# A change to a kernel

A Trainium2 kernel in raw Bass. Each change is traced through the code before it is run; then its result is given, and at the end why.

## The inputs

From the reference program:

~~~python
D_MODEL = 1024
BATCH = 1
SEQ = 512
DEPTH = 1
D_MIX = D_MODEL
ATTN_QK_DIM = 32
ATTN_V_DIM = 2 * ATTN_QK_DIM
N_ATTN_HEADS = (D_MIX // 2) // ATTN_V_DIM
W_ATTN_QK = N_ATTN_HEADS * 2 * ATTN_QK_DIM
W_ATTN = N_ATTN_HEADS * ATTN_V_DIM
ROT_DIM = ATTN_QK_DIM // 4
ROPE_THETA = 500000.0
Q_BLOCK = 128
POS_OFFSET_MAX = 1024
S5_GROUP_CH = 16
S5_STATE = 64
W_S5 = D_MIX - W_ATTN
S5_GROUPS = W_S5 // S5_GROUP_CH
S5_MIN_STEP = 1e-3
S5_MAX_STEP = 1e-1
D_IN_PROJ = 2 * W_ATTN_QK + W_ATTN + W_S5
N_EXPERTS = 32
TOP_K = 4
D_FF = D_MODEL
SWIGLU_ALPHA = 1.702
SWIGLU_LIMIT = 7.0
MOE_BLOCK = 128
RMS_EPS = 1e-6
kernel_name = "hybrid_diffattn_s5_moe_block"
~~~

The reference program's inputs, by name, type and shape:

~~~text
x: float32 [1, 512, 1024]
c: float32 [1, 1024]
positions: int32 [1, 512]
ada_w: float32 [1, 1024, 6144]
ada_b: float32 [1, 6144]
norm1_w: float32 [1, 1024]
w_in: float32 [1, 1024, 2048]
q_norm_w: float32 [1, 32]
k_norm_w: float32 [1, 32]
lambda_q1: float32 [1, 32]
lambda_k1: float32 [1, 32]
lambda_q2: float32 [1, 32]
lambda_k2: float32 [1, 32]
subln_w: float32 [1, 64]
s5_lambda_re: float32 [1, 2, 32, 64]
s5_lambda_im: float32 [1, 2, 32, 64]
s5_log_step: float32 [1, 2, 32]
s5_b_re: float32 [1, 2, 32, 64, 16]
s5_b_im: float32 [1, 2, 32, 64, 16]
s5_cmat_re: float32 [1, 2, 32, 16, 64]
s5_cmat_im: float32 [1, 2, 32, 16, 64]
s5_d: float32 [1, 512]
s5_glu_w: float32 [1, 512, 512]
s5_glu_b: float32 [1, 512]
s5_out_norm_w: float32 [1, 512]
w_out: float32 [1, 1024, 1024]
norm2_w: float32 [1, 1024]
router_w: float32 [1, 1024, 32]
router_b: float32 [1, 32]
mlp1_w: float32 [1, 32, 1024, 2048]
mlp1_b: float32 [1, 32, 2048]
mlp2_w: float32 [1, 32, 1024, 1024]
mlp2_b: float32 [1, 32, 1024]
~~~

## The kernel

This version passes the check below. Parts that the changes do not touch are left out, as marked.

~~~python
import math
from contextlib import ExitStack
import numpy as np
import concourse.bass as bass
from concourse import mybir
F32 = mybir.dt.float32
F32R = mybir.dt.float32r
BF16 = mybir.dt.bfloat16
I32 = mybir.dt.int32
U32 = mybir.dt.uint32
ALU = mybir.AluOpType
ACT = mybir.ActivationFunctionType
AX = mybir.AxisListType
P = 128
KIB = 1024
S, D = 512, 1024
KT = D // P
NT = S // P
HEADS, QK, DV = 8, 32, 64
ROT_HALF = 4
ROPE_THETA = 500000.0
STEPS = 8
POOL_LAGS = (4, 5, 6, 7, 8)
CHUNKS = S // STEPS
GC, NG, NP = 16, 32, 64
DG = 2 * NG
# ... lines 27 to 89 left out
def bc(ap, axis, n, shape):
    return ap.unsqueeze(axis).to_broadcast(shape)
# ... lines 92 to 103 left out
def program(nc, I, out):
    ctx = ExitStack()
    def at(name, kib, shape, dt=F32):
        return nc.alloc_sbuf_tensor_at(name, shape, dt, offset=SBUF0 + int(kib * KIB))
    def sem(name):
        return ctx.enter_context(nc.semaphore(name))
    with ctx:
        K0 = 204.5
        ident = at("ident", K0, [P, P])
# ... lines 113 to 119 left out
        dcol = at("dcol", K0 + 1.8125, [P, NG])
# ... lines 121 to 123 left out
        qk_s = at("qk_small", K0 + 2.0625, [P, 3, 2 * HEADS])
        sq_s = at("sq_small", 204.34375, [P, 32])
        cbc = at("c_bcast", K0 + 2.25, [P, KT, 32])
        rr = at("sum_recip", 204, [P, 2, HEADS, 2])
# ... lines 128 to 133 left out
        BS = at("b_scaled", 48, [P, GC, DG])
        pool_tmp = at("tmp_pool", 52, [P, DG, GC])
# ... lines 136 to 142 left out
        adab = at("ada_b_rows", 60, [P, 2, 512])
# ... lines 144 to 149 left out
        mrow = at("ada_row", 78, [P, 512])
        slab3 = at("ada_slab3", 80, [P, 2, 2048])
        half = [at("ada_half0", 132, [P, 2048]), at("ada_half1", 140, [P, 2048])]
        qm = at("q_masked", 80, [P, 2, 4, 4, P])
        wout = [at("w_out0", 32, [P, 4, D]), at("w_out1", 80, [P, 4, D])]
        outM = at("out_ops", 96, [P, DG, STEPS + 1, GC])
        hT = at("h_T", 132, [P, KT, S])
        uT = at("u_T", 148, [P, 4, S])
        U = at("u_chunks", 148, [P, NG, CHUNKS])
        P2 = at("p2", 156, [P, DG, GC])
# ... lines 160 to 167 stand in the diff
        S2 = at("state_ir", 32, [P, DG, CHUNKS])
        toep = at("toeplitz", 0, [P, NG, P])
        BB = at("b_nat", 172, [DG, 3, NP * GC])
# ... lines 171 to 173 left out
        PW = at("powers", 190, [P, 2, STEPS + 1, DG])
# ... lines 175 to 193 left out
        Yg = at("s5_y", 140, [P, 2, STEPS, 2, 4, GC])
# ... lines 195 to 291 left out
        bank = [ctx.enter_context(nc.psum_tensor(f"bank{i}", [P, 512], F32)) for i in range(8)]
# ... lines 293 to 295 left out
        names = """ident_ready  s5_nat lam_loaded c_loaded ada_b_loaded x_loaded param_loaded
          pe_prep cq_ready bx_ready nat_dup af_ready inraw_ready in_tr in_done outm_ready k_mm k_ev kd_ready kp_half
           qm_ready dve_prep ada_mm ada_row ada_tr ada_col m_rt mod_stored mod_loaded dve act pool   lam_e act_trig
          row_rt x_ready x_tr h_ev u_mm xp_read xp_ready u_ev slab_loaded u_loaded q_mm q_sq q_ss head_rt q_n q_tr q_ev v_ev s_zero s_mm s_ev s_swapped scan_done
          sc_mm sc_max sc_exp a_ready a_tr a_ev pv_mm o_copied o_ss o_n o_tr o_ev
          y_mm y_sq y_cube y_sig y_done y_tr y_ev g_mm g_sig s_act s_sq s5_done
          mixer_w_loaded norm_router_loaded xr_loaded  mix_mm x1_ready x1_stored  m_sq h2_ready h2_stored0 h2_stored1 h2_tr h2_ev
          r_mm lg_ready g_exp route_in part_mm blocks_ready consts2 bias_src bias_ready sel_ready d_ready
          oh_ready idx_mm idx_ready idx_next idx_out xs_loaded idx_sum scat_ready xs_tr x_ev
          w_used g_min g_sg lin_step act_ready act_tr act_ev y2_ev y2_stored
          fin_rows0 fin_rows1 fin_rows2 fin_done fin_stored""".split()
        s = {n: sem(n) for n in names}
        ring_sem = [sem(f"ring_loaded{i}") for i in range(RING)]
# ... lines 309 to 316 left out
        xv = I["x"][0].rearrange("(j i) d -> i j d", i=STEPS)
        ov = out[0].rearrange("(j i) d -> i j d", i=STEPS)
        h2_v = dram["h2_rows"].rearrange("s (j d) -> (s j) d", j=TILES)
# ... lines 320 to 325 stand in the diff
            return ada_v[:, 2 * (n % 4):2 * (n % 4) + 2, 2048 * (n // 4):2048 * (n // 4) + 2048]
        @block.sync
        def _(sp):
# ... lines 329 to 340 left out
            for j in range(4):
                sp.dma_start(adab0[32 * j:32 * j + 32], I["ada_b"][0][512 * j:512 * j + 512].partition_broadcast(32)).then_inc(s["ada_b_loaded"], 16)
            for j in range(2):
                sp.dma_start(n1r[64 + 32 * j:96 + 32 * j], I["norm1_w"][0][512 * j:512 * j + 512].partition_broadcast(32)).then_inc(s["ada_b_loaded"], 16)
            sp.wait_ge(s["ada_mm"], 2)
            w_in_chunk(U_SLOT, 3)
            sp.wait_ge(s["ada_mm"], 3)
# ... lines 348 to 352 left out
            u_v = dram["u_rows"].rearrange("(g c) (i j) -> i c g j", c=GC, i=STEPS)
            for i in range(STEPS):
                sp.dma_start(U[i * GC:(i + 1) * GC], u_v[i]).then_inc(s["u_loaded"], 16)
            sp.wait_ge(s["s_zero"], 2)
            for di in range(2):
                sp.wait_ge(s["s_ev"], 4 * di + 4)
                for k in range(2):
                    sp.dma_start(S2[64 * k:64 * k + 64, di * NG:di * NG + NG],
                                 S1[64 - 64 * k:128 - 64 * k, di * NG:di * NG + NG]).then_inc(s["s_swapped"], 16)
            def late_half(i):
                if i >= 2:
                    sp.wait_ge(s["ada_mm"], 4 + i - 1)
                r, k = 1 + i // KT, i % KT
                sp.dma_start(half[i % 2][:], ada_v[:, k, 2048 * r:2048 * r + 2048]).then_inc(ring_sem[i % 2 + 1], 16)
# ... lines 367 to 369 left out
            for r in range(2):
                for j in range(4):
                    o = 2048 * (r + 1) + 512 * j
                    sp.dma_start(adab[32 * j:32 * j + 32, r], I["ada_b"][0][o:o + 512].partition_broadcast(32)).then_inc(s["ada_b_loaded"], 16)
            sp.wait_ge(s["q_mm"], 12)
            late_half(0)
            late_half(1)
# ... lines 377 to 415 stand in the diff
            sp.wait_ge(s["mod_stored"], 32)
            for t in range(3, NT):
                for k in range(2):
                    sp.dma_start(xr[64 * k:64 * k + 64, t, :], xv[2 * t + k]).then_inc(s["xr_loaded"], 16)
            sp.wait_ge(s["pv_mm"], NT * HEADS)
            for q in range(3):
                sp.dma_start(bsrc[32 * q:32 * q + 32, 0:2048], I["mlp1_b"][0]).then_inc(s["bias_src"], 16)
                sp.dma_start(bsrc[32 * q:32 * q + 32, 2048:3072], I["mlp2_b"][0]).then_inc(s["bias_src"], 16)
            sp.wait_ge(s["o_ev"], NT)
# ... lines 425 to 429 left out
            sp.dma_start(gluw[:], I["s5_glu_w"][0].rearrange("(k p) n -> p k n", p=P)).then_inc(s["norm_router_loaded"], 16)
            sp.dma_start(n2w[:], I["norm2_w"][0].partition_broadcast(P)).then_inc(s["norm_router_loaded"], 16)
            sp.dma_start(rw[:], I["router_w"][0].rearrange("(k p) n -> p k n", p=P)).then_inc(s["norm_router_loaded"], 16)
            sp.dma_start(rb[:], I["router_b"][0].partition_broadcast(P)).then_inc(s["norm_router_loaded"], 16)
            def chunk(n, e=None):
                c = n % CPE
                e = slice(n // CPE, n // CPE + 1) if e is None else bass.ds(e, 1)
# ... lines 437 to 449 left out
            sp.wait_ge(s["mix_mm"], NT)
# ... lines 451 to 460 left out
            sp.wait_ge(s["mix_mm"], 2 * NT)
            sp.wait_ge(s["x1_ready"], NT)
# ... lines 463 to 466 left out
            sp.wait_ge(s["h2_tr"], NT)
            sp.wait_ge(s["h2_ready"], NT)
            sp.wait_ge(s["x1_stored"], 16 * NT)
# ... lines 470 to 502 left out
        def _(pool):
# ... lines 504 to 526 left out
            for i in range(STEPS):
                pool.dma_start(dcol[i * GC:(i + 1) * GC, :], I["s5_d"][0].rearrange("(g c) -> c g", c=GC)).then_inc(s["param_loaded"], 16)
# ... lines 529 to 531 left out
            for k, part in ((0, 0), (1, 1), (2, 0)):
                pool.tensor_copy(CC[:, :, k, :], cnat[:, part]).then_inc(s["nat_dup"], 1)
# ... lines 534 to 545 left out
            pool.memset(S1[:, 0:NG, 0:1], 0.0).then_inc(s["s_zero"], 1)
            pool.memset(S1[:, NG:2 * NG, CHUNKS - 1:CHUNKS], 0.0).then_inc(s["s_zero"], 1)
# ... lines 548 to 565 left out
            pool.tensor_copy(BS[:].rearrange("p c g -> p g c"), P2[:]).then_inc(s["outm_ready"], 1)
# ... lines 567 to 634 left out
            pool.wait_ge(s["mix_mm"], NT)
# ... lines 636 to 667 left out
            pool.wait_ge(s["x1_ready"], NT)
            ch(pool.memset(xs[:], 0.0))
            pool.wait_ge(s["h2_stored0"], 32)
            pool.wait_ge(s["h2_stored1"], 32)
# ... lines 672 to 700 left out
        def _(act):
# ... lines 702 to 723 left out
            for b in range(2):
                act.activation(CP[:].rearrange("p g (h t) -> p t g h", h=2)[:, 4 * b:4 * b + 4],
                               bank[b][:].rearrange("p (t g h) -> p t g h", t=4, h=2), ACT.Identity,
                               scale=sgn[:, 1:2]).then_inc(s["cq_ready"], 1)
                act.activation(CQ[:].rearrange("p g (h t) -> p t g h", h=2)[:, 4 * b:4 * b + 4],
                               bank[2 + b][:].rearrange("p (t g h) -> p t g h", t=4, h=2), ACT.Identity,
                               scale=-1.0).then_inc(s["cq_ready"], 1)
            act.wait_ge(s["pe_prep"], 3)
            for b in range(2):
                act.activation(P2[:, :, 8 * b:8 * b + 8], bank[4 + b][:].rearrange("p (c g) -> p g c", g=DG), ACT.Identity).then_inc(s["bx_ready"], 1)
                act.activation(Q2[:, :, 8 * b:8 * b + 8], bank[6 + b][:].rearrange("p (c g) -> p g c", g=DG), ACT.Identity,
                               scale=sgn[:, 0:1]).then_inc(s["bx_ready"], 1)
            act.wait_ge(s["pe_prep"], 4)
            act.activation(AF[:].rearrange("p a g -> p (a g)"), bank[1][:, 0:4 * DG], ACT.Identity).then_inc(s["af_ready"], 1)
# ... lines 738 to 743 left out
            act.activation(modc[:].rearrange("p (j m) -> p m j", j=4),
                           bank[1][:].rearrange("p (m j x) -> p m j x", m=4, x=32)[:, :, :, 0], ACT.Identity).then_inc(s["ada_col"], 1)
            act.wait_ge(s["ada_col"], 1)
            for k in range(KT):
                act.wait_ge(s["x_tr"], k + 1)
                act.activation(hT[:, k, :], bank[(k + 2) % 8][:], ACT.Identity, scale=modc[:, KT + k:KT + k + 1],
                               bias=modc[:, k:k + 1]).then_inc(s["h_ev"], 1)
            act.wait_ge(s["u_mm"], 1)
            for n in range(4):
                act.activation(uT[:, n, :], bank[2 + n][:], ACT.Identity).then_inc(s["u_ev"], 1)
            def in_out(n):
                act.wait_ge(s["in_tr"], n + 1)
                act.activation(inT[:, 4 * n:4 * n + 4, :].rearrange("p g m -> p (g m)"), bank[2 + n % 4][:], ACT.Identity).then_inc(s["in_done"], 1)
# ... lines 757 to 763 left out
            def qk_out(n):
                act.wait_ge(s["q_tr"], n + 1)
                act.activation(qkT[:, n // 4, :, (n % 4) * P:(n % 4) * P + P],
                               bank[QB[n % 4]][:].rearrange("p (b n) -> p b n", n=P), ACT.Identity).then_inc(s["q_ev"], 1)
            def scan_inputs(n):
                act.wait_ge(s["s_mm"], n + 1)
                o = 1 if n < 4 else 0
                act.activation(S1[:, 8 * n:8 * n + 8, o:o + CHUNKS - 1],
                               bank[2 + n % 4][:].rearrange("p (g j) -> p g j", j=CHUNKS)[:, :, 1 - o:CHUNKS - o],
                               ACT.Identity).then_inc(s["s_ev"], 1)
# ... lines 774 to 781 stand in the diff
                in_out(n)
            qk_rms(2)
            qk_out(0)
# ... lines 785 to 799 left out
            for n in range(8):
                kernels(n)
# ... lines 802 to 806 left out
            for n in range(4):
                act.wait_ge(s["q_mm"], 8 + n + 1)
                act.activation(vv[:, n, :], bank[2 + n][:], ACT.Identity).then_inc(s["v_ev"], 1)
# ... lines 810 to 814 left out
            def o_out(t):
                act.wait_ge(s["o_tr"], t + 1)
                if t == 2:
                    act.wait_ge(s["kp_half"], 32 * STEPS)
                act.activation(cat_a[t][:].rearrange("p k n -> p (k n)"), bank[7][:],
                               ACT.Identity).then_inc(s["o_ev"], 1)
            def probs_out(m):
# ... lines 822 to 824 left out
                act.activation(aT[:, m % 2].rearrange("p k q -> p (k q)"), bank[4][:],
                               ACT.Identity).then_inc(s["a_ev"], 1)
            def q_masked(t, m):
                act.activation(qm[:, t % 2, m], qkT[:, 0, :, t * P:(t + 1) * P], ACT.Identity,
                               scale=strip[:, m:m + 1]).then_inc(s["qm_ready"], 1)
            act.wait_ge(s["ident_ready"], 3)
            act.wait_ge(s["q_ev"], 8)
            for m in range(4):
# ... lines 833 to 840 stand in the diff
                    act.wait_ge(s["sc_max"], 2 * n + c + 1)
                    act.activation(score_bank(n, 1)[:] if c else ee[:, n % 2, :], score_bank(n, c)[:], ACT.Exp, scale=-1.0,
                                   bias=att_s[:, n % 2, c:c + 1],
# ... lines 844 to 853 stand in the diff
                    q_masked(t + 1, h - 1)
            probs_out(NT * HEADS - 2)
            probs_out(NT * HEADS - 1)
            o_out(NT - 2)
            o_root(NT - 1)
            o_out(NT - 1)
# ... lines 860 to 873 left out
            for n in (0, 2, 1, 3):
                act.wait_ge(s["y_tr"], 1 + (0, 2, 1, 3).index(n))
                act.activation(yT[:, n, :], bank[n][:], ACT.Identity).then_inc(s["y_ev"], 1)
# ... lines 877 to 887 left out
            for n in range(4):
                act.activation(cat_s[:, n, :], sT[:, n, :], ACT.Identity, scale=outw[:, n:n + 1]).then_inc(s["s5_done"], 1)
            act.wait_ge(s["g_mm"], 5)
            act.activation(rs[:, 0, :], bank[4][:, 0:NT], ACT.Sqrt, scale=1.0 / 512, bias=sgn[:, 2:3]).then_inc(s["s_sq"], 1)
            def x1_squares(t):
                act.wait_ge(s["x1_ready"], t + 1)
                act.dma_start(dram["x1_rows"][t * P:(t + 1) * P, :], x1[:, t, :]).then_inc(s["x1_stored"], 16)
# ... lines 895 to 898 left out
                act.nop().then_inc(s["m_sq"], 1)
# ... lines 900 to 903 left out
            def h2_out(t):
                act.wait_ge(s["h2_ready"], t + 1)
                act.dma_start(dram["h2_rows"][t * P:(t + 1) * P, :], h2[:, t % 2, :]).then_inc(s[f"h2_stored{t % 2}"], 16)
                act.wait_ge(s["h2_tr"], t + 1)
                for k in range(2):
                    act.activation(h2T[:, 4 * k:4 * k + 4, :].rearrange("p k n -> p (k n)"), bank[4 + k][:],
                                   ACT.Identity).then_inc(s["h2_ev"], 1)
# ... lines 911 to 922 left out
            def x_out(v):
                act.wait_ge(s["xs_tr"], v)
                act.activation(xT[:].rearrange("p k n -> p (k n)"), bank[3][:, 0:ZW], ACT.Identity).then_inc(s["x_ev"], 1)
# ... lines 926 to 928 left out
            def act_out(q, b2):
                act.wait_ge(s["act_tr"], b2 + (q + 1))
                act.activation(actT[:, q].rearrange("p k n -> p (k n)"), bank[4 + q][:, 0:GW], ACT.Identity).then_inc(s["act_ev"], 1)
# ... lines 932 to 945 left out
        def _(dve):
            ch = Chain(dve, s["dve"])
            def tt(o, a, b_, op):
                return dve.tensor_tensor(o, a, b_, op)
# ... lines 950 to 952 left out
            dve.tensor_copy(cbc[:], bc(ccol[:, 2, :], 2, 32, [P, KT, 32])).then_inc(s["dve_prep"], 1)
# ... lines 954 to 1029 left out
            dve.wait_ge(s["ada_mm"], 4)
            dve.wait_ge(s["ada_b_loaded"], 96)
            tt(row0[:], bank[0][:], adab0[:], ALU.add).then_inc(s["ada_row"], 1)
            dve.wait_ge(s["ada_row"], 1)
            dve.scalar_tensor_tensor(row0[64:128], row0[64:128], 1.0, n1r[64:128], ALU.add, ALU.mult).then_inc(s["ada_row"], 1)
# ... lines 1035 to 1045 left out
            TG = t1[:].rearrange("p (g c) -> p g c", c=GC)
            TH = tB[:].rearrange("p (g c) -> p g c", c=GC)
            p2g, q2g = P2, Q2
            inv_v = inT[:].rearrange("p g (i c) -> p g i c", c=GC)
            for i in range(STEPS):
                for di, pwr in ((0, 7 - i), (1, i)):
                    g = slice(di * NG, di * NG + NG)
                    pr, pi = (bc(PW[:, q, pwr, g], 2, GC, [P, NG, GC]) for q in range(2))
# ... lines 1054 to 1058 left out
            lags = [l for l in range(STEPS + 1) if l not in POOL_LAGS]
            def out_lag(l):
                for di, pwr in ((0, l), (1, 8 - l)):
                    g = slice(di * NG, di * NG + NG)
                    pr, pi = (bc(PW[:, q, pwr, g], 2, GC, [P, NG, GC]) for q in range(2))
# ... lines 1064 to 1067 left out
            def qk_norm(n):
                t, w = n % 4, n // 4
                bk = bank[QB[t]]
# ... lines 1071 to 1078 left out
                NGP = 2 * HEADS
                ch(tt(X, bk[:].rearrange("p (g d) -> p g d", d=QK), bc(qk_s[:, 2, :], 2, QK, [P, NGP, QK]), ALU.mult))
                ch(tt(X, X, bc(qkw[:, w, :], 1, NGP, [P, NGP, QK]), ALU.mult))
                cb, sb_ = (bc(cs[:, q, t, :], 1, NGP, [P, NGP, ROT_HALF]) for q in range(2))
# ... lines 1083 to 1086 left out
                ch.free(tt(R[:, 2], b_, cb, ALU.mult))
                ch(tt(R[:, 3], a, sb_, ALU.mult))
                ch.free(tt(a, R[:, 0], R[:, 1], ALU.subtract))
# ... lines 1090 to 1101 stand in the diff
            ch(tt(lamv[:, 4:5], lamv[:, 3:4], lamv[:, 2:3], ALU.subtract))
            ch(dve.tensor_scalar(lamv[:, 5:6], lamv[:, 4:5], -LAMBDA_INIT, None, ALU.add))
            dve.wait_ge(s["lam_e"], 5)
# ... lines 1105 to 1114 left out
            def o_copy(t):
                dve.wait_ge(s["pv_mm"], HEADS * (t + 1))
                bk = bank[6]
                if t:
                    dve.wait_ge(s["o_tr"], t)
                dve.tensor_tensor(o_n[:, 0, :].rearrange("p (h d) -> p h d", d=DV), bk[:].rearrange("p (h d) -> p h d", d=DV),
                                  bc(rr[:, t % 2, :, 0], 2, DV, [P, HEADS, DV]), ALU.mult).then_inc(s["o_copied"], 1)
# ... lines 1122 to 1126 left out
            def o_scale(t):
                dve.wait_ge(s["head_rt"], 2 * NT + t + 1)
                ch(dve.reciprocal(qk_s[:, 2, 0:8], qk_s[:, 1, 0:8]))
                O = o_n[:, 0, :].rearrange("p (h d) -> p h d", d=DV)
                ch(tt(O, O, bc(qk_s[:, 2, 0:8], 2, DV, [P, HEADS, DV]), ALU.mult))
                ch(tt(O, O, bc(subw[:], 1, HEADS, [P, HEADS, DV]), ALU.mult))
# ... lines 1133 to 1138 stand in the diff
                    dve.wait_ge(s["sc_mm"], 2 * (n + 1))
                    for c in range(2):
                        dve.tensor_reduce(att_s[:, n % 2, c:c + 1], score_bank(n, c)[:], AX.X, ALU.min).then_inc(s["sc_max"], 1)
                if n >= 1:
                    m = n - 1
                    dve.wait_ge(s["sc_exp"], 2 * n)
                    rm = rr[:, (m // HEADS) % 2, m % HEADS, :]
                    ch(dve.reciprocal(rm, att_s[:, m % 2, 4:6]))
                    ch(dve.tensor_scalar(att_s[:, m % 2, 6:7], att_s[:, m % 2, 4:5], rm[:, 1:2], lamv[:, 5:6], ALU.mult, ALU.mult))
                    dve.scalar_tensor_tensor(ee[:, m % 2, :], score_bank(m, 1)[:], att_s[:, m % 2, 6:7],
                                             ee[:, m % 2, :], ALU.mult, ALU.add).then_inc(s["a_ready"], 1)
                if n % HEADS == 3 and n > HEADS:
# ... lines 1151 to 1165 stand in the diff
            def y_cubic(n):
                dve.wait_ge(s["y_sq"], n + 1)
                dve.scalar_tensor_tensor(cube[:, n], cube[:, n], 1.0 / GELU_B, bank[n][:], ALU.add, ALU.mult).then_inc(s["y_cube"], 1)
            def y_gelu(n):
                dve.wait_ge(s["y_sig"], n + 1)
                tt(Yg[:, n // 2, :, n % 2].rearrange("p i q c -> p q i c"), bank[n][:].rearrange("p (q i c) -> p q i c", q=4, c=GC),
                   cube[:, n].rearrange("p (q i c) -> p q i c", q=4, c=GC), ALU.mult).then_inc(s["y_done"], 1)
# ... lines 1173 to 1180 left out
            def attn_rows(t):
                dve.wait_ge(s["mix_mm"], t + 1)
                if t == 0:
                    dve.wait_ge(s["mod_loaded"], 16)
                    dve.wait_ge(s["xr_loaded"], 32 * NT)
                    dve.wait_ge(s["y_mm"], 4)
                for k in range(2):
                    cc_ = slice(512 * k, 512 * k + 512)
# ... lines 1189 to 1206 left out
            def order_positions():
# ... lines 1208 to 1217 left out
                dve.tensor_copy(visB[:], bc(tabv[:, 2:2 + PMAX], 2, E, [E, PMAX, E])).then_inc(s["route_in"], 1)
# ... lines 1219 to 1230 left out
            dve.wait_ge(s["norm_router_loaded"], 64)
# ... lines 1232 to 1247 left out
            def mix_rows(t):
                dve.wait_ge(s["mix_mm"], NT + t + 1)
                if t:
                    dve.wait_ge(s["x1_ready"], t)
# ... lines 1252 to 1256 left out
                tt(x1[:, t], x1[:, t], tmpB[:], ALU.add).then_inc(s["x1_ready"], 1)
            def sum_rows(t):
                dve.wait_ge(s["m_sq"], t + 1)
                tt(SQ(t, 2), SQ(t, 0), SQ(t, 1), ALU.add).then_inc(s["row_rt"], 1)
            def norm_rows(t):
                dve.wait_ge(s["m_rt"], t + 1)
                ch(dve.reciprocal(SQ(t, 4), SQ(t, 3)))
                if t >= 2:
                    dve.wait_ge(s[f"h2_stored{t % 2}"], 16 * (t // 2))
                    dve.wait_ge(s["h2_tr"], t - 1)
                ch(dve.scalar_tensor_tensor(h2[:, t % 2], x1[:, t], SQ(t, 4), mod[:, 2], ALU.mult, ALU.mult))
                tt(h2[:, t % 2], h2[:, t % 2], mod[:, 1], ALU.add).then_inc(s["h2_ready"], 1)
# ... lines 1269 to 1302 left out
            dve.tensor_copy(nbB[:], bc(partn[:, 2, :], 2, P, [E, PMAX, P])).then_inc(s["route_in"], 1)
# ... lines 1304 to 1333 left out
            def rows(v):
                dve.wait_ge(s["idx_mm"], v * 2 - 1)
                dve.tensor_copy(rsel[:], bc(bank[6][0:4, 0:BLK], 1, TILES, [4, TILES, BLK])).then_inc(s["idx_sum"], 1)
# ... lines 1337 to 1417 left out
        def _(pe):
            mm, tr = pe.matmul, pe.transpose
            pe.wait_ge(s["ident_ready"], 1)
            pe.wait_ge(s["c_loaded"], 16)
            tr(bank[7][:, 0:KT], crow[:], ident[0:KT, 0:KT]).then_inc(s["pe_prep"], 1)
# ... lines 1423 to 1437 left out
            def ada(n, w, bk):
# ... lines 1439 to 1443 left out
                last.then_inc(s["ada_mm"], 1)
# ... lines 1445 to 1447 left out
            def late_ada(i):
                pe.wait_ge(ring_sem[i % 2 + 1], 32 + 16 * (i // 2 + 1))
                k = i % KT
                for j in range(4):
                    last = mm(bank[7][32 * j:32 * j + 32, :], cbc[:, k, :], half[i % 2][:, 512 * j:512 * j + 512],
                              start=(k == 0), stop=(k == KT - 1))
                last.then_inc(s["ada_mm"], 1)
# ... lines 1455 to 1467 left out
            for q in range(4):
                last = tr(bank[1][:, q * DG:(q + 1) * DG], quad[:, q].rearrange("p a b -> p (a b)"), ident[0:DG, 0:DG])
# ... lines 1470 to 1472 left out
            pe.wait_ge(s["ada_row"], 2)
            pe.wait_ge(s["af_ready"], 1)
            for m in range(4):
                last = tr(bank[1][:, m * P:(m + 1) * P], row0[:, m * P:(m + 1) * P], ident[:])
# ... lines 1477 to 1481 left out
            for k in range(KT):
                pe.wait_ge(s["h_ev"], max(k + 1, 4))
                for n in range(4):
                    last = mm(bank[2 + n][:], ring[:, U_SLOT, k, n * P:(n + 1) * P], hT[:, k, :],
                              start=(k == 0), stop=(k == KT - 1))
            last.then_inc(s["u_mm"], 1)
            def proj(slot, loads, t, bk):
                if t == 0:
                    pe.wait_ge(ring_sem[slot], 16 * loads)
                for k in range(KT):
                    last = mm(bk[:], hT[:, k, t * P:(t + 1) * P], ring[:, slot, k, :], start=(k == 0), stop=(k == KT - 1))
                last.then_inc(s["q_mm"], 1)
            def qk_tr(n):
                bk = bank[QB[n % 4]]
                pe.wait_ge(s["q_n"], n + 1)
                for b in range(4):
                    last = tr(bk[:, b * P:(b + 1) * P], stg[:, n % 2, b * P:(b + 1) * P], ident[:])
                last.then_inc(s["q_tr"], 1)
            def chunk_inputs(n):
                if n >= 4:
                    pe.wait_ge(s["s_ev"], n - 3)
                bk = bank[2 + n % 4]
                for g in range(8):
                    d = 8 * n + g
                    last = mm(bk[:, g * 64:g * 64 + 64], inT[:, d, :], U[:, d % NG, :], start=True, stop=True)
                last.then_inc(s["s_mm"], 1)
            def kernels(n):
                if n == 8:
                    pe.wait_ge(s["v_ev"], 4)
                if n >= 9:
                    pe.wait_ge(s["k_ev"], n)
# ... lines 1513 to 1524 stand in the diff
            pe.wait_ge(s["h_ev"], KT)
            def in_turn(n):
                if n >= 4:
                    pe.wait_ge(s["in_done"], n - 3)
                for g in range(4):
                    last = tr(bank[2 + n % 4][:, g * P:(g + 1) * P], inT[:, 4 * n + g, :], ident[:])
# ... lines 1531 to 1545 left out
            pe.wait_ge(s["u_loaded"], 16 + 16 * STEPS)
# ... lines 1547 to 1560 left out
            for n in range(8):
                kernels(n)
            pe.wait_ge(s["k_ev"], 8)
# ... lines 1564 to 1569 left out
            def scores(n):
                t, h = n // HEADS, n % HEADS
                for c in range(2):
# ... lines 1573 to 1578 left out
                    mm(score_bank(n, c)[:], qm[:, t % 2, g % 4, g // 4, :], qkT[:, 1, g // 4, :],
                       start=True, stop=True).then_inc(s["sc_mm"], 1)
            def values(n):
                t, h = n // HEADS, n % HEADS
# ... lines 1583 to 1585 left out
                for k in range(NT):
                    last = mm(bank[6][:, h * DV:(h + 1) * DV], aT[:, n % 2, k, :], vv[:, k, h * DV:(h + 1) * DV],
                              start=(k == 0), stop=(k == NT - 1))
# ... lines 1589 to 1599 stand in the diff
            for n in range(NT * HEADS + 3):
                if n < NT * HEADS:
                    scores(n)
                if 2 <= n <= NT * HEADS + 1:
# ... lines 1604 to 1606 left out
                        pe.wait_ge(s["a_ev"], m)
                    for k in range(NT):
                        last = tr(bank[4][:, k * P:(k + 1) * P], ee[:, m % 2, k * P:(k + 1) * P], ident[:])
# ... lines 1610 to 1625 stand in the diff
                return bank[p // 4][64 * h:64 * h + 64, (p % 4) * P:(p % 4) * P + P]
            for p in range(16):
                for h in range(2):
                    g = 16 * h + p
                    mm(y_out(p, h), U[:, g, :], toep[:, g, :], start=(p % 4 == 0), stop=False, skip_group_check=True)
            o_tr(NT - 1)
            pe.wait_ge(s["scan_done"], 1)
            for p in range(16):
                for h in range(2):
                    g = 16 * h + p
                    mm(y_out(p, h), S1[:, g, :], outM[:, g, 1:STEPS + 1, :].rearrange("p l c -> p (l c)"),
                       start=False, stop=False, skip_group_check=True)
                for h in range(2):
                    g = 16 * h + p
                    last = mm(y_out(p, h), S1[:, NG + g, :], outM[:, NG + g, 0:STEPS, :].rearrange("p l c -> p (l c)"),
# ... lines 1641 to 1643 left out
            def mix_part(t, part):
                for k in range(2):
                    for c in range(4):
                        last = mm(bank[(0 if part else 4) + 2 * (t % 2) + k][:],
                                  cat_s[:, c, t * P:(t + 1) * P] if part else cat_a[t][:, c, :],
                                  wout[part][:, c, 512 * k:512 * k + 512], start=(c == 0), stop=(c == 3))
                last.then_inc(s["mix_mm"], 1)
            pe.wait_ge(s["o_ev"], NT)
            pe.wait_ge(s["mixer_w_loaded"], 32)
            mix_part(0, 0)
            mix_part(1, 0)
            for n in (0, 2, 1, 3):
# ... lines 1656 to 1663 left out
                for i in range(STEPS):
                    last = tr(bank[n][:, 64 * i:64 * i + 64],
                              Yg[r:r + 64, n % 2, i].rearrange("p b q c -> p (b q c)"),
                              ident[r:r + 64, r:r + 64])
# ... lines 1668 to 1671 left out
            pe.wait_ge(s["norm_router_loaded"], 64)
            for n in range(4):
                for k in range(4):
                    last = mm(bank[n][:], gluw[:, k, n * P:(n + 1) * P], yT[:, k, :], start=(k == 0), stop=(k == 3))
# ... lines 1676 to 1681 left out
            for t in range(NT):
                for k in range(4):
                    last = mm(bank[4][:, t:t + 1], sqT[:, k, t * P:(t + 1) * P], ones[:, 0:1], start=(k == 0), stop=(k == 3))
            last.then_inc(s["g_mm"], 1)
            def mix(t):
                if t >= 2:
                    pe.wait_ge(s["x1_ready"], t - 1)
                mix_part(t, 1)
            def h2_turn(t):
                pe.wait_ge(s["h2_ready"], t + 1)
# ... lines 1692 to 1694 left out
                else:
                    pe.wait_ge(s["h2_ev"], 2 * t)
                for k in range(KT):
                    last = tr(bank[4 + k // 4][:, (k % 4) * P:(k % 4) * P + P], h2[:, t % 2, k * P:(k + 1) * P], ident[:])
                last.then_inc(s["h2_tr"], 1)
            def router(t):
                pe.wait_ge(s["h2_ev"], 2 * (t + 1))
                if t:
                    pe.wait_ge(s["lg_ready"], t)
                for k in range(KT):
                    last = mm(bank[6][:, 0:E], h2T[:, k, :], rw[:, k, :], start=(k == 0), stop=(k == KT - 1))
                last.then_inc(s["r_mm"], 1)
            pe.wait_ge(s["mixer_w_loaded"], 48)
            pe.wait_ge(s["s5_done"], 4)
            pe.wait_ge(s["s_act"], 4)
            mix(0)
            mix(1)
            mix(2)
            h2_turn(0)
# ... lines 1714 to 1720 left out
            pe.wait_ge(s["x1_ready"], NT)
            for q in range(2):
                mm(bank[3][0:E, 0:E], onb[:, 0:E], mask[:, q, :], start=(q == 0), stop=(q == 1))
            for q in range(2):
                last = mm(bank[3][0:E, E:E + 1], mask[:, q, :], onb[:, 0:1], start=(q == 0), stop=(q == 1))
# ... lines 1726 to 1728 left out
            for i in range(PMAX):
                last = mm(bank[0][0:E, i * E:i * E + E], visB[:, i, :], ident[0:E, 0:E], start=True, stop=True)
            last.then_inc(s["part_mm"], 1)
            pe.wait_ge(s["route_in"], 5)
            mm(bank[1][:, 0:E], eB[:], ordm[:], start=True, stop=True).then_inc(s["part_mm"], 1)
            router(3)
            pe.wait_ge(s["m_sq"], NT)
            pe.wait_ge(s["route_in"], NT + 2)
            for q in range(NT):
                mm(bank[2][0:E, 0:1], mask[:, q, :], onb[:, 0:1], start=(q == 0), stop=(q == NT - 1))
            for t in range(NT):
                for q in range(t + 1):
                    last = mm(bank[7][:, t * E:(t + 1) * E], tri[:] if q == t else onb[:], mask[:, q, :], start=(q == 0), stop=(q == t))
            last.then_inc(s["part_mm"], 1)
            pe.wait_ge(s["route_in"], NT + 3)
            for i in range(PMAX):
                mm(bank[2][0:V, P:2 * P], visoh[:, i, :], nbB[:, i, :], start=(i == 0), stop=(i == PMAX - 1))
            for i in range(PMAX):
                last = mm(bank[0][:, 0:(2 * PMAX - 1) * E], nbB[:, i, :], less[:, i].rearrange("p a e -> p (a e)"),
# ... lines 1748 to 1750 left out
            mm(bank[1][:, 0:V], cvB[:], tri[0:V, 1:V + 1], start=True, stop=True).then_inc(s["part_mm"], 1)
            pe.wait_ge(s["bias_ready"], 1)
            pe.wait_ge(s["sel_ready"], 1)
            def rows(v):
                pe.wait_ge(s["oh_ready"], v)
                for q in range(NT * TOPK):
                    last = mm(bank[6][0:4, 0:BLK], tokid[:, q, :], ohs[:, q, :], start=(q == 0), stop=(q == NT * TOPK - 1))
                last.then_inc(s["idx_mm"], 1)
            def row_columns(v):
                pe.wait_ge(s["idx_sum"], v * 2 - 1)
                mm(bank[6][:, P:P + 2], rsel[:].rearrange("p j r -> p (j r)"), pick[:], start=True, stop=True).then_inc(s["idx_mm"], 1)
# ... lines 1762 to 1814 left out
            def table_sums():
# ... lines 1816 to 1818 left out
                mm(bank[6][:, 128:128 + TABLE], rows_of, tabT[:], start=True, stop=True).then_inc(s["idx_mm"], 1)
# ... lines 1820 to 1865 left out
~~~

## The check

Each version is built for the chip and then run in the instruction-level simulator with its race detector on. The run must end, and the outputs must be finite and agree with the reference within bounds. A version can fail by a data race, a semaphore race, a deadlock, NaN or inf, wrong values, a read of memory that it has not written, or a refusal by the build. The simulator fills memory that was never written with NaN and refuses most reads of bytes that still belong to an earlier tile. The race detector takes semaphore waits and drains, with what follows from them, as order. Queue order serves between TensorE's matmuls and transposes, except in the row-tile case below; on another engine it does not order a compute instruction's write after an earlier compute instruction's read, whatever the distance. It also counts as data races, when nothing orders them, two engines on one PSUM bank and 32-partition quadrant, reads included; two matmuls from different row tiles of one tiling mode into one bank and quadrant; and two Pool instructions in which different Q7 cores both read or both write the same 16 partitions, the cores being counted from each operand's start partition. A wait on an engine's compute instruction covers its earlier compute instructions. Most reads of SBUF or PSUM bytes last written under another tensor's name are refused, padding included.

## Change 1, to the kernel above

~~~diff
--- before.py
+++ after.py
@@ -160,8 +160,8 @@
         Q2 = at("q2", 160, [P, DG, GC])
         CP = at("cp", 164, [P, DG, GC])
         CQ = at("cq", 168, [P, DG, GC])
-        kpad = at("kpad", 156, [GC, NG // 2, 15, GC])
-        kdiag = at("k_diag", 171, [GC, NG // 2, GC])
+        kpad = at("kpad", 156, [32 + GC, NG // 2, 15, GC])
+        kdiag = at("k_diag", 171, [32 + GC, NG // 2, GC])
         cat_a = [at(f"cat_attn{t}", k, [P, 4, P]) for t, k in enumerate((200, 202, 156, 158))]
         cat_s = at("cat_s5", 164, [P, 4, S])
         S1 = at("state_ri", 16, [P, DG, CHUNKS])
@@ -320,6 +320,9 @@
         ys_v = dram["ys_rows"].rearrange("s (j d) -> (s j) d", j=TILES)
         U_SLOT, Q_SLOT, K_SLOT, V_SLOT = 1, 2, 0, 0
         QB = (0, 1, 6, 7)
+        LATE_AT = tuple(range(8, 16)) + tuple(range(17, 25))
+        TURN_AT = (16, 25, 31)
+        ROW_AT = (16, 25)
         def score_bank(n, c):
             return bank[(1, 3, 5)[n % 3]] if c else bank[(0, 2)[n % 2]]
         def slab_src(n):
@@ -377,39 +380,37 @@
             def toeplitz(part, i):
                 gsl = slice(part * NG // 2, (part + 1) * NG // 2)
                 sp.dma_start(toep[i * GC:(i + 1) * GC, gsl, :].rearrange("p g (a c) -> p g a c", c=GC),
-                             kpad[:, :, 7 - i:15 - i, :]).then_inc(s["kp_half"], 16)
+                             kpad[32 * part:32 * part + GC, :, 7 - i:15 - i, :]).then_inc(s["kp_half"], 16)
             sp.wait_ge(s["kd_ready"], 2)
             for i in range(STEPS):
                 toeplitz(0, i)
-            sp.wait_ge(s["kp_half"], 16 * STEPS)
+            late_half(2)
             sp.wait_ge(s["kd_ready"], 4)
             for i in range(4):
                 toeplitz(1, i)
-            late_half(2)
+            late_half(3)
             for i in range(4, STEPS):
                 toeplitz(1, i)
             def store_mod(r):
                 sp.wait_ge(s["ada_row"], r + 3)
                 sp.dma_start(dram["mod_rows"][0, 2048 * r:2048 * r + 2048].rearrange("(j n) -> j n", j=4),
                              mrow[0:P:32, :]).then_inc(s["mod_stored"], 16)
-            for i in range(3, 10):
+            for i in range(4, 10):
                 late_half(i)
             store_mod(0)
             late_half(10)
             sp.wait_ge(s["mod_stored"], 16)
             sp.wait_ge(s["kp_half"], 32 * STEPS)
             sp.dma_start(gate1[:], dram["mod_rows"][0, 0:D].partition_broadcast(P)).then_inc(s["mod_loaded"], 16)
-            late_half(11)
+            for i in range(11, 16):
+                late_half(i)
             sp.wait_ge(s["scan_done"], 1)
             w_out_v = I["w_out"][0].rearrange("(k p) n -> p k n", p=P)
             for k in range(2):
                 sp.dma_start(wout[0][:, 2 * k:2 * k + 2], w_out_v[:, 2 * k:2 * k + 2]).then_inc(s["mixer_w_loaded"], 16)
-                late_half(12 + k)
             for t in range(3):
                 for k in range(2):
                     sp.dma_start(xr[64 * k:64 * k + 64, t, :], xv[2 * t + k]).then_inc(s["xr_loaded"], 16)
-                if t < 2:
-                    late_half(14 + t)
             store_mod(1)
             sp.wait_ge(s["sc_mm"], 2 * NT * HEADS)
             sp.dma_start(wout[1][:], w_out_v[:, 4:8]).then_inc(s["mixer_w_loaded"], 16)
@@ -774,8 +775,9 @@
             def kernels(n):
                 act.wait_ge(s["k_mm"], n + 1)
                 bk = bank[2 + n % 2] if n < 8 else bank[7]
-                act.activation(kpad[:, 2 * (n % 8):2 * (n % 8) + 2].rearrange("p g a c -> p (g a c)"),
-                               bk[0:GC, 0:480], ACT.Identity).then_inc(s["k_ev"], 1)
+                r = slice(32 * (n // 8), 32 * (n // 8) + GC)
+                act.activation(kpad[r, 2 * (n % 8):2 * (n % 8) + 2].rearrange("p g a c -> p (g a c)"),
+                               bk[r, 0:480], ACT.Identity).then_inc(s["k_ev"], 1)
             qk_rms(0)
             qk_rms(1)
             for n in range(4):
@@ -833,8 +835,8 @@
                 q_masked(0, m)
             for n in range(NT * HEADS):
                 t, h = n // HEADS, n % HEADS
-                if h == 0 and t >= 2:
-                    o_out(t - 2)
+                if n - 1 in TURN_AT:
+                    o_out(TURN_AT.index(n - 1))
                 if n >= 2:
                     act.wait_ge(s["a_tr"], n - 1)
                 for c in range(2):
@@ -844,10 +846,8 @@
                                    accum_out=att_s[:, n % 2, 4 + c:5 + c]).then_inc(s["sc_exp"], 1)
                 if n >= 2:
                     probs_out(n - 2)
-                if 7 <= n < 15:
-                    if n == 7:
-                        act.wait_ge(s["kp_half"], 16 * STEPS)
-                    kernels(n + 1)
+                if n < 8:
+                    kernels(n + 8)
                 if h == 4 and t:
                     o_root(t - 1)
                 if 1 <= h <= 4 and t + 1 < NT:
@@ -1090,12 +1090,13 @@
                 ch(tt(b_, R[:, 2], R[:, 3], ALU.add))
                 dve.nop().then_inc(s["q_n"], 1)
             def kernel_diag(half):
+                r = slice(32 * half, 32 * half + GC)
                 dve.wait_ge(s["k_ev"], 8 * half + 8)
-                dve.tensor_tensor(kdiag[:], bc(ident[0:GC, 0:GC], 1, NG // 2, [GC, NG // 2, GC]),
-                                  bc(dcol[0:GC, half * NG // 2:half * NG // 2 + NG // 2], 2, GC, [GC, NG // 2, GC]),
+                dve.tensor_tensor(kdiag[r], bc(ident[r, r], 1, NG // 2, [GC, NG // 2, GC]),
+                                  bc(dcol[r, half * NG // 2:half * NG // 2 + NG // 2], 2, GC, [GC, NG // 2, GC]),
                                   ALU.mult).then_inc(s["kd_ready"], 1)
                 dve.wait_ge(s["kd_ready"], 2 * half + 1)
-                dve.tensor_tensor(kpad[:, :, 7, :], kpad[:, :, 7, :], kdiag[:], ALU.add).then_inc(s["kd_ready"], 1)
+                dve.tensor_tensor(kpad[r, :, 7, :], kpad[r, :, 7, :], kdiag[r], ALU.add).then_inc(s["kd_ready"], 1)
             ch(dve.tensor_scalar(subw[:], subw[:], 1.0 - LAMBDA_INIT, None, ALU.mult))
             ch(dve.tensor_scalar(qkw[:, 0, :], qkw[:, 0, :], -(QK ** -0.5), None, ALU.mult))
             dve.wait_ge(s["lam_e"], 4)
@@ -1133,6 +1134,13 @@
                 dve.nop().then_inc(s["o_n"], 1)
             dve.wait_ge(s["q_ev"], 8)
             for n in range(NT * HEADS + 1):
+                if n in ROW_AT:
+                    r = ROW_AT.index(n)
+                    dve.wait_ge(s["ada_mm"], 12 + 8 * r)
+                    dve.wait_ge(s["ada_b_loaded"], 96 + 128)
+                    if r:
+                        dve.wait_ge(s["mod_stored"], 16)
+                    tt(mrow[:], bank[7][:], adab[:, r], ALU.add).then_inc(s["ada_row"], 1)
                 if n % HEADS == 3 and n > HEADS:
                     o_copy(n // HEADS - 1)
                 if n < NT * HEADS:
@@ -1151,15 +1159,8 @@
                     o_squares(n // HEADS - 1)
                 if n % HEADS == 5 and n > HEADS:
                     o_scale(n // HEADS - 1)
-                if n == 15:
+                if n == 10:
                     kernel_diag(1)
-                if n in (23, 31):
-                    r = (23, 31).index(n)
-                    dve.wait_ge(s["ada_mm"], 12 + 8 * r)
-                    dve.wait_ge(s["ada_b_loaded"], 96 + 128)
-                    if r:
-                        dve.wait_ge(s["mod_stored"], 16)
-                    tt(mrow[:], bank[7][:], adab[:, r], ALU.add).then_inc(s["ada_row"], 1)
             o_copy(NT - 1)
             o_squares(NT - 1)
             o_scale(NT - 1)
@@ -1513,12 +1514,13 @@
                 elif n >= 2:
                     pe.wait_ge(s["k_ev"], n - 1)
                 bk = bank[2 + n % 2] if n < 8 else bank[7]
+                r = slice(32 * (n // 8), 32 * (n // 8) + GC)
                 for q in range(2):
                     g = 2 * n + q
                     o = q * 240
-                    mm(bk[0:GC, o + 112:o + 240], BS[:, :, g],
+                    mm(bk[r, o + 112:o + 240], BS[:, :, g],
                        outM[:, g, 0:STEPS, :].rearrange("p l c -> p (l c)"), start=(q == 0), stop=False, skip_group_check=True)
-                    last = mm(bk[0:GC, o:o + P], BS[:, :, NG + g],
+                    last = mm(bk[r, o:o + P], BS[:, :, NG + g],
                               outM[:, NG + g, 1:STEPS + 1, :].rearrange("p l c -> p (l c)"), start=False, stop=(q == 1),
                               skip_group_check=True)
                 last.then_inc(s["k_mm"], 1)
@@ -1589,11 +1591,9 @@
                 last.then_inc(s["pv_mm"], 1)
             def o_tr(t):
                 pe.wait_ge(s["o_n"], t + 1)
-                if t:
+                pe.wait_ge(s["ada_row"], min(t, 1) + 3)
+                if t >= 2:
                     pe.wait_ge(s["o_ev"], t)
-                    pe.wait_ge(s["ada_row"], min(t, 2) + 2)
-                else:
-                    pe.wait_ge(s["k_ev"], 16)
                 for k in range(4):
                     last = tr(bank[7][:, k * P:(k + 1) * P], o_n[:, 0, k * P:(k + 1) * P], ident[:])
                 last.then_inc(s["o_tr"], 1)
@@ -1610,16 +1610,17 @@
                     last.then_inc(s["a_tr"], 1)
                 if n >= 3:
                     values(n - 3)
-                if 7 <= n < 15:
-                    kernels(n + 1)
-                if 2 * HEADS <= n < 4 * HEADS:
-                    if n % HEADS == 0:
-                        pe.wait_ge(s["o_ev"], n // HEADS - 1)
-                    if n == 3 * HEADS:
-                        pe.wait_ge(s["ada_row"], 3)
-                    late_ada(n - 2 * HEADS)
-                if n % HEADS == 7 and n > HEADS:
-                    o_tr(n // HEADS - 1)
+                if n < 8:
+                    kernels(n + 8)
+                if n in LATE_AT:
+                    i = LATE_AT.index(n)
+                    if i == 0:
+                        pe.wait_ge(s["k_ev"], 16)
+                    if i == 8:
+                        pe.wait_ge(s["o_ev"], 1)
+                    late_ada(i)
+                if n in TURN_AT:
+                    o_tr(TURN_AT.index(n))
             pe.wait_ge(s["sc_exp"], 2 * NT * HEADS)
             pe.wait_ge(s["kp_half"], 32 * STEPS)
             def y_out(p, h):
~~~

### Trace

Step 1, the hunks in order.
- `kpad` and `kdiag` grow from 16 to `32 + GC` = 48 partitions; bytes per partition and offsets are unchanged.
- New schedule tuples: LATE_AT = 8..15 and 17..24, TURN_AT = (16, 25, 31), ROW_AT = (16, 25).
- SP: `toeplitz` reads `kpad[32*part...]`; the `kp_half` 128 wait goes; the `late_half` calls move.
- ACT `kernels`: for n>=8, bank 7 and kpad at partitions 32..47; the 128 wait goes; `o_out` and `kernels` move.
- DVE: `kernel_diag` uses slice `r`, half 1 moves to n==10; the `mrow` adds move to n=16 and 25.
- PE: `kernels` outputs to `bk[r]`; `o_tr` waits change; kernels, `late_ada` and `o_tr` move.

Step 2, sizes and tenants. kpad takes 16*15*16*4 = 15360 B, so 156..171 KiB; kdiag takes 1024 B, 171..172, ending where `b_nat` begins. P2, Q2, CP and CQ cover 156..172 on all partitions. Could the new rows 32..47 meet a live reader of those? The printed accesses to these tensors span all partitions, so the first eight kernels already overwrite bytes of the same instructions. Kernels 8..15 follow them on the same chain of `k_mm` waits. The `outm_ready` waits are among the omitted lines. Rows 16..31 are never touched.

Step 3, is each read kpad byte written under that name? Per n, columns o+112..o+239 and o..o+127 with o = 0, 240 fill 0..479. ACT copies all 480 into two groups, and n=8..15 fill groups 0..15 of rows 32..47. `kernel_diag(1)` rewrites lag 7 of those rows. So the DMA source `kpad[32:48, :, 7-i:15-i, :]` is full, 16 partitions as before.

Step 4, PSUM legality and flags. The output starts at partition 32, a legal column tile; M=16 fits it and K is 128. The first matmul (q==0) has start, clearing bank 7's quadrant 1 bits. The next overwrites 0..111 and adds on 112..127. For q=1 the bits of 240..479 are clear, so the first write overwrites. Accumulation is right. This agrees with the Trainium skill's PSUM page, where the start clears the bank in the written quadrants. ACT reads partitions 32..47 into 32..47.

Step 5, DVE operands. `ident[32:48, 32:48]` is an identity block. `dcol[i * GC:(i + 1) * GC, :]` is filled for all eight i, so rows 32..47 (i=2) hold channels 0..15, and columns 16..31 hold groups 16..31. Both SBUF inputs start in quadrant 1, so the Vector engine page's hang does not arise. The wait on `param_loaded` is left out; the same tensor's row 0 needs it as well, but whether it covers i=2 cannot be seen. `kd_ready` runs 1, 2, 3, 4, with the wait of 3 between kdiag's write and read.

Step 6, removed `kp_half` 128 waits. ACT's kept kernels 8..15 from overwriting rows that toeplitz(0) still read. Rows are now disjoint, 0..15 against 32..47. Remaining waits are all 256 = 16 DMAs * 16, the full total, so no partial count can be misread.

Step 7, bank 7 by hand. Before kernels(8) the last users are qk work. `pe.wait_ge(s["v_ev"], 4)` orders PE after ACT's earlier instructions. ACT waits `q_ev` 8 before qm, and scores(0) precedes kernels(8) on PE; its own wait is omitted. Is the `qk_out` read before v_ev? It is called well ahead of the v copies for at least tile 0; later calls are in omitted lines.
kernels(9) waits `k_ev` 9, kernels(15) waits 15. At n=8, `k_ev` 16 precedes late_ada(0). Late_ada(0..7) at n=8..15 accumulate with nothing else in bank 7. DVE n=16 waits `ada_mm` 4+8 = 12. PE n=16 o_tr(0) waits `ada_row` 3, after two initial increments and the row add. ACT n=17 runs o_out(0); PE n=17 waits `o_ev` 1. Late_ada(8..15) runs n=17..24, with start at i=8. DVE n=25 waits `ada_mm` 20; o_tr(1) waits `ada_row` 4. o_tr(2) at 31 waits `o_ev` 2, from ACT n=26; o_tr(3) waits `o_ev` 3. Every handover of bank 7 is closed.

Step 8, does any wait circle back? ACT n=0 kernels(8) needs PE n=0, before PE n=1 asks for `k_ev` 9. DVE n=10 needs `k_ev` 16, from ACT n=7.
SP: late_half(2) waits `ada_mm` 5 (PE n=8); kd_ready 4 comes at DVE n=10; late_half(3) follows. PE n=10 late_ada(2) needs only late_half(2). PE n=11 late_ada(3) needs late_half(3), thus DVE n=10, whose needs are scores(10) and `sc_exp` 20 from ACT n=9. No circle.
Late_half(9) waits 12 (PE n=15). store_mod(0) waits ada_row 3 (DVE n=16, before its score wait). Late_half(10) waits 13 (PE n=17), and PE n=19 uses it. Late_half(11) waits 14 (PE n=18), needed at n=20. Late_half(15) waits 18 (PE n=22), needed at n=24. The intervening mod_stored and kp_half waits concern DMAs already issued.

Step 9, the o chain. o_scale(0) runs at DVE n=13, o_tr(0) at PE 16, and o_copy(1) at DVE 19 waits `o_tr` 1. o_scale(1) at 21, o_tr(1) at 25, o_copy(2) at 27 waits 2. o_scale(2) at 29, o_tr(2) at 31, o_copy(3) after the loop waits 3. ACT's o_out(2) is not in the loop (32 is out of range), but `o_out(NT - 2)` after it supplies it, with its 256 wait before overwriting 156 KiB. Four turns, four copies.

Step 10, other moved accesses. mrow's second add waits `mod_stored` 16; adab needs 96+128, all issued before late_half(0). half0/half1 reload only after the matmul two back: late_half(i) waits late_ada(i-2). wout[0] and xr still follow `scan_done`, now with `ada_mm` 18 rather than 15 to 16 ahead of them. late_half(12..15) lose a scan_done edge, but write the same two buffers as late_half(0..11), which never had it. Earlier tenants of mrow, gate1 and xr are in omitted lines; `kp_half` 256 still precedes gate1. toep's second half is written earlier, yet after SP's `q_mm` 12 wait and kd_ready 4.

Step 11, weighing. No fault is met in the printed lines. The riskiest new access is ACT writing kpad rows 32..47 while toeplitz(0) DMAs read rows 0..15; `r = slice(32 * (n // 8), 32 * (n // 8) + GC)` separates them. Remaining risk lies in omitted tenants and the dcol load wait. The forecast is a pass.

Verdict before the run: it passes the check (chance of passing: 83 in 100).

### Result

The version failed with a semaphore race.

~~~text
SemaphoreRace: PE (I-7935) waits for semaphore $181 mixer_w_loaded >= 32, which can be met by SP (I-354) (incremented it to 16), SP (I-355) (incremented it to 32) and also by SP (I-355) (incremented it to 32), SP (I-365) (incremented it to 48): on hardware the wait may pass after either.
~~~

## Trying a fix

PE's wait for `mixer_w_loaded` >= 32 counts the two `wout[0]` loads, SP I-354 (16) and I-355 (32). I-365 is the `wout[1]` load (48). It follows `sc_mm` 64, which PE reaches before its wait, so it is not ordered after the wait and must follow the counted increments. Formerly `late_half(14)` and `late_half(15)` came after both `wout[0]` loads. Their full increments land behind earlier writes on every engine, and they led through `late_ada`, `ada_row` 4 and `store_mod(1)` to I-365. The change's `for i in range(11, 16):` puts all late halves before `wout[0]` and cuts that path. A wait for 32 on SP before I-365 restores it; placed there, it leaves the new `late_half` schedule and the `xr` loads alone. The other printed split count, `mod_stored`, already has SP's wait for 16.

~~~diff
--- before.py
+++ after.py
@@ -414,4 +414,5 @@
             store_mod(1)
             sp.wait_ge(s["sc_mm"], 2 * NT * HEADS)
+            sp.wait_ge(s["mixer_w_loaded"], 32)
             sp.dma_start(wout[1][:], w_out_v[:, 4:8]).then_inc(s["mixer_w_loaded"], 16)
             sp.wait_ge(s["mod_stored"], 32)
~~~

SP now issues the third load only after both counted increments have arrived, so 48 cannot stand in for 32 at PE's wait. Both awaited loads are already issued and need nothing later from SP, so no deadlock arises, and no count or byte changes. The `gate1` load still precedes `late_half(11)` to `late_half(15)`, which keeps its own completion ordered. A second race, hidden until now, could sit in left-out tenants of `toep` or `xr`; that risk is moderate. Chance of passing: 86 in 100.

The patched version passed the check.

The run confirms that SP's wait for 32 closes the race; on a chip it was not run. The patch cures the fault, giving up `wout[1]` loading while `wout[0]` is in flight. "The other printed split count" is false: `ada_b_loaded` is waited at 96 and at 96 + 128. The claim that the `xr` loads are left alone holds for t below 3; those of `range(3, NT)` also follow the new wait.

## Why change 1 failed

An increment that a wait did not count, and that could stand in for one it did, is safe only when ordered after that wait or after the increments it counted. The Trainium skill's DMA page agrees that DMAs in flight on one semaphore can fill its count early. Before the change, `late_ada(13)`, at n=29, already waited for a load queued behind both `wout[0]` loads. A chip could multiply by unlanded `wout[0]` data (not run).

The trace in hindsight. Step 10 went wrong. It noted that "late_half(12..15) lose a scan_done edge" and checked what the moved loads lost, never what the `wout[0]` loads lost when no `late_half` followed them. Step 6 asked whether a partial count could be misread, but only for `kp_half`; `mixer_w_loaded`, waited at 32 and then 48, was not visited.

The removed lines, the three increments and `pe.wait_ge(s["mixer_w_loaded"], 32)` are all printed. Asking what makes the first two loads complete before the third is issued would have left only `ada_row` 4 and `sc_mm` 64, which no longer depend on them. Step 11 then placed the remaining risk in omitted tenants and the dcol load wait, though this fault stands in printed lines.

Step 10's numbers are also off. `late_half(i)` waits `ada_mm` 3 + i, so the two `wout[0]` loads formerly had 14 and 15 ahead of them, and the `xr` loads for t = 0, 1, 2 had 16, 17 and 18, not "15 to 16".

To carry over. When DMAs are reordered on a queue, check every semaphore shared by several loads and waited at a partial total: find what orders the next load's increment after the partial wait, or after the increments of the earlier loads; either is enough. Then see whether that order relied on a DMA that has moved in front of the earlier loads.
